# A change to a kernel

A Trainium2 kernel in raw Bass. Each change is traced through the code before it is run; then its result is given, and at the end why.

## The inputs

From the reference program:

~~~python
D_MODEL = 1024
BATCH = 1
SEQ = 512
DEPTH = 2
DEC_BATCH = 8
DEC_SEQ = 1
PAST_LEN = 2048
PAGE_SIZE = 128
MIX_HALF = D_MODEL // 2
SC_WIDTH = MIX_HALF
SC_K = 3
GLA_HEADS = 4
GLA_DV = MIX_HALF // GLA_HEADS
GLA_DK = GLA_DV // 2
GLA_RANK = 16
GLA_TAU = 16.0
GLA_CHUNK = 16
FOX_HEADS = 8
FOX_HD = MIX_HALF // FOX_HEADS
Q_BLOCK = 128
FOX_BIAS_LO = 3.0
FOX_BIAS_HI = 12.0
CF_WIDTH = MIX_HALF
CF_K = 31
D_FF = ((8 * D_MODEL + 3 * 256 - 1) // (3 * 256)) * 256
DN_ALPHA = (2 * DEPTH) ** 0.25
DN_BETA = (8 * DEPTH) ** -0.25
EPS = 1e-5
AB_SPLITS = (SC_WIDTH, SC_WIDTH, SC_WIDTH, GLA_HEADS * GLA_DK, GLA_HEADS * GLA_DK, GLA_HEADS * GLA_DV, GLA_HEADS * GLA_DV, GLA_RANK)
CD_SPLITS = (FOX_HEADS * FOX_HD, FOX_HEADS * FOX_HD, FOX_HEADS * FOX_HD, FOX_HEADS, CF_WIDTH, CF_WIDTH)
F32 = jnp.float32
kernel_name = 'hybrid_conv_gla_fox_conformer_step'
~~~

The reference program's inputs, by name, type and shape:

~~~text
x_prompt: float32 [1, 512, 1024]
x_sample: float32 [8, 1, 1024]
state_conv_a: float32 [8, 2, 512]
state_gla: float32 [8, 4, 64, 128]
cache_k: float32 [160, 128, 8, 64]
cache_v: float32 [160, 128, 8, 64]
cache_logf: float32 [160, 128, 8]
state_conv_d: float32 [8, 30, 512]
page_table: int32 [8, 16]
ab_w_in: float32 [1024, 3088]
ab_conv_w: float32 [3, 512]
gla_w_gate2: float32 [16, 256]
gla_b_gate: float32 [256]
gla_norm_g: float32 [128]
ab_w_out: float32 [1024, 1024]
cd_w_in: float32 [1024, 2568]
fox_b_f: float32 [8]
cf_conv_w: float32 [31, 512]
cf_conv_b: float32 [512]
cf_ln_g: float32 [512]
cf_ln_b: float32 [512]
cd_w_out: float32 [1024, 1024]
ffn_w_in: float32 [2, 1024, 5632]
ffn_w_out: float32 [2, 2816, 1024]
ln_g: float32 [2, 2, 1024]
ln_b: float32 [2, 2, 1024]
~~~

## The kernel

This version passes the check below. Parts that the changes do not touch are left out, as marked.

~~~python
from contextlib import ExitStack
import numpy as np
import concourse.bass as bass
from concourse import mybir
F32 = mybir.dt.float32
F32R = mybir.dt.float32r
BF16 = mybir.dt.bfloat16
I32 = mybir.dt.int32
ALU = mybir.AluOpType
ACT = mybir.ActivationFunctionType
AX = mybir.AxisListType.X
P = 128
D = 1024
KD = D // P
TP = 512
TS = 8
T = TP + TS
# ... lines 18 to 22 left out
KF = DFF // P
HALF_KF = KF // 2
ALPHA = float(4 ** 0.25)
EPS = 1e-5
GUESS = 3
CENTERED = (3, 4, 0, 5, 1, 6, 2, 7)
CENTERED_AT = {4: (0, 1, 2), 5: (3, 4), 6: (5, 6), 7: (7,)}
NEG = -1e30
GC = TP // P
# ... lines 32 to 37 stand in the diff
TILES_CD = 20
AB_V, AB_Q, AB_K, AB_CG, AB_HV, AB_BG, AB_G = 0, 4, 6, 8, 12, 16, 20
CD_Q, CD_K, CD_V, CD_GATE, CD_A = 0, 4, 8, 12, 16
_PARAMS = [("ln_g", 32), ("ln_b", 32), ("conv_a", 12), ("conv_d", 124), ("cf_b", 4), ("cf_g", 4), ("cf_lb", 4),
           ("b_gate", 2), ("norm_g", 1), ("b_f", 1), ("w_gate2", 256), ("w_r", 128), ("w_f", 320)]
PARAM_AT, _n = {}, 0
for _name, _w in _PARAMS:
    PARAM_AT[_name] = _n
    _n += _w
PARAM_COLS = _n
# ... lines 48 to 50 left out
def bass_hybrid_step(nc, A, O):
    with ExitStack() as ctx:
        base = (nc.sbuf_base + 31) // 32 * 32
        def at(name, shape, offset, dt=F32):
            return nc.alloc_sbuf_tensor_at(name, shape, dt, offset=base + offset)
        def sem(name):
            return ctx.enter_context(nc.semaphore(name))
        TB = T * 4
        x = at("x", [P, KD, T], 0)
        o_xs = KD * TB
        xh = at("xh", [P, KD, T], o_xs, F32R)
        xl = at("xl", [P, KD, T], o_xs + KD * TB, F32R)
        o_w = o_xs + 2 * KD * TB
# ... lines 64 to 76 left out
        par = keep("par", [P, PARAM_COLS])
# ... lines 78 to 84 left out
        conv_a_state = keep("conv_a_state", [P, 4, TS, 2])
        tap_t = at("tap_t", [P, 4 - DVE_TILES, TP], small[0])
        o_lf_pages = small[0]
# ... lines 88 to 97 left out
        assert base + small[0] <= nc.sbuf_usable_end, (base + small[0], nc.sbuf_usable_end)
        def par_of(name, w):
            return par[:, PARAM_AT[name]:PARAM_AT[name] + w]
# ... lines 101 to 110 left out
        assert base + small[0] <= nc.sbuf_usable_end, (base + small[0], nc.sbuf_usable_end)
# ... lines 112 to 118 left out
        kwtok = at("kwtok", [P, GC, 256], o_xs)
        gla_s = at("gla_s", [P, GC, 2, P], o_xs + 4096)
        sam_q = at("sam_q", [P, NB, 2, 32], o_xs + 8192)
        sam_copy = at("sam_copy", [P, 512], o_xs + 10240)
# ... lines 123 to 130 left out
        qk = [at("qk0", [P, 2, TP], o_lf_pages), at("qk1", [P, 2, TP], o_gate_t)]
        vsam = at("vsam", [NB, 512], o_rstd)
        pj2 = at("pj2", [P, TILES_CD, T], o_z)
        U_PAD = CF_TAPS - 1
        upad = at("upad", [P, 4, U_PAD + TP], o_z + CD_A * TB)
        o_k = o_z + TILES_CD * TB + 384
        assert 4 * (U_PAD + TP) * 4 <= 4 * TB + 384
        pages = at("pages", [P, 4, 4, 512], o_k)
        o_d = o_k + 32768
        lf_later = at("lf_later", [P, PAGES, 64], o_d)
        frow = [at(f"frow{i}", [40, T], o) for i, o in enumerate((o_gate_t, o_gate_t + TB, o_d + 8448, o_d + 8448 + TB,
                                                                  o_d + 8448 + 2 * TB))]
        squares_d = at("squares_d", [P, 4, T], o_k)
# ... lines 144 to 150 stand in the diff
        grow = at("grow", [P, 512], o_xs + 20480)
        hrow = at("hrow", [P, 512], o_xs + 22528)
        q_st = [at(f"q_st{i}", [P, 512], o) for i, o in enumerate((o_xs + 16384, o_gate_t))]
        v_st = [at(f"v_st{i}", [P, GC, P], o) for i, o in enumerate((o_xs + 18432, o_gate_t + TB))]
        k_st = [at("k_st0", [P, 512], o_xs + 28672), rstd]
        o_hsel = o_d + 8448 + 3968
        assert o_hsel + 4096 <= o_z + zone
        hsel = [at(f"hsel{i}", [P, 2, 512], o) for i, o in enumerate((o_xs + 24576, o_hsel))]
        score_rows = at("score_rows", [P, 512], o_d + 8448 + TB)
        v_rows = at("v_rows", [P, 512], o_xs + 30720)
        assert 30720 + 2048 <= 2 * KD * TB
        p_blocks = at("p_blocks", [P, 2, PAGES, 32], o_d + 4352)
        ps = ctx.enter_context(nc.psum_tensor("ps", [P, 8, 512], F32))
# ... lines 164 to 166 left out
        conv_d_in = sem("conv_d_in")
        w_landed = [sem(f"w_landed{i}") for i in range(RAW)]
        w_rounded = sem("w_rounded")
        w_rest = sem("w_rest")
        slot_used = sem("slot_used")
        x_hi = sem("x_hi")
        x_split = sem("x_split")
        acc_free = [sem(f"acc_free{i}") for i in range(2)]
        dve_own = sem("dve_own")
        act_own = sem("act_own")
        pool_own = sem("pool_own")
        setup = sem("setup")
        ln_in = sem("ln_in")
        ln_first = sem("ln_first")
        ln_guess = sem("ln_guess")
        ln_part = sem("ln_part")
        ln_added = sem("ln_added")
        ln_middle = sem("ln_middle")
        ln_squared = sem("ln_squared")
        ln_sum = sem("ln_sum")
        ln_centered = sem("ln_centered")
        ln_sq = sem("ln_sq")
        ln_var = sem("ln_var")
        ln_veps = sem("ln_veps")
        ln_std = sem("ln_std")
        ln_scaled = sem("ln_scaled")
        ln_out = sem("ln_out")
# ... lines 194 to 211 left out
        f_sum, f_pre, f_log, f_done, later_in, later_sum, decay_ready, rows_used, q_staged, ks_copied, kt_done, p_staged, v_masked = (
            sem(n) for n in ("f_sum", "f_pre", "f_log", "f_done", "later_in", "later_sum", "decay_ready", "rows_used", "q_staged", "ks_copied",
                          "kt_done", "p_staged", "v_masked"))
        fox_staged, s_ready, neg_max, exp_done, p_ready, p_turned, pt_copied, pv_done, o_evac = (
            sem(n) for n in ("fox_staged", "s_ready", "neg_max", "exp_done", "p_ready", "p_turned", "pt_copied", "pv_done", "o_evac"))
        self_in, self_sum = sem("self_in"), sem("self_sum")
        page_in = [sem(f"page_in{i}") for i in range(4)]
        lf_in = sem("lf_in")
# ... lines 220 to 226 stand in the diff
        for name, slots, tiles in (("ab_in", 24, 24), ("ab_out", 8, 8), ("f0_in", 44, 44), ("f0_out", 16, 8),
                                   ("cd_in", 20, 20), ("cd_out", 8, 8), ("f1_in", 44, 44), ("f1_out", 16, 8)):
            PH[name] = (s0, slots, t0, tiles)
            s0, t0 = s0 + slots, t0 + tiles
        SLOTS = s0
        BLOCKS = {"f0_out": HALF_KF, "f1_out": HALF_KF}
        def halves(ap):
            return ap.rearrange("p (h n) -> p h n", h=2)
        @block.sync
        def _(sp):
            for c in range(2):
                sp.dma_start(x[:, 4 * c:4 * c + 4, :], A["xt"][:, 4 * c:4 * c + 4, :]).then_inc(x_in, 16)
            sp.dma_start(par[:], A["params"]).then_inc(par_in, 16)
# ... lines 240 to 291 left out
            def values(b):
                for half in range(2):
                    page_slots(A["cache_v"], b * PAGES + 8 * half, [b * 4 + (32 + 2 * half), b * 4 + (33 + 2 * half)])
# ... lines 295 to 297 left out
            sp.dma_start(ext_d[:, :, :, 0:CF_TAPS - 1], A["conv_d_state"]).then_inc(conv_d_in, 16)
# ... lines 299 to 305 left out
            for c in range(4):
                sp.wait_ge(ln_out, 3 * KD + 4 + 2 * c + 2)
# ... lines 308 to 311 left out
        def _(act):
            own = [0]
            def link(ins):
                own[0] += 1
                ins.then_inc(act_own, 1)
                act.wait_ge(act_own, own[0])
# ... lines 318 to 365 left out
            def split_rows(src, k):
                nc.scalar.activation(xh[:, k, :], src, ACT.Copy).then_inc(x_hi, 1)
            def normalise_d():
                g, b = par_of("cf_g", 4), par_of("cf_lb", 4)
                base = LN_BASE[D_LN]
                for k in range(4):
                    act.wait_ge(ln_centered, base + k + 1)
                    nc.scalar.activation(squares_d[:, k, :], pj2[:, CD_GATE + k, :], ACT.Square).then_inc(ln_sq, 1)
                act.wait_ge(ln_veps, D_LN + 1)
                nc.scalar.activation(rstd[:], rstd[:], ACT.Sqrt, bias=eps_c[:, 0:1]).then_inc(ln_std, 1)
                for k in range(4):
# ... lines 377 to 382 stand in the diff
                    for i in CENTERED_AT.get(m, ()):
                        act.wait_ge(ln_centered, base + i + 1)
                        if i >= 2:
                            act.wait_ge(ln_added, 6 * of_d + i - 1)
                        nc.scalar.activation((gate_t if i == 0 else hid_t)[:], x[:, CENTERED[i], :], ACT.Square).then_inc(ln_sq, 1)
                return after_tile
            def product_and_squares(name, idx):
                after_tile = squares_of(idx)
                if name in BLOCKS:
# ... lines 392 to 394 left out
            def normalise_x(idx, split):
                at_g, at_b = (PARAM_AT[n] + 8 * LN_OF[idx] for n in ("ln_g", "ln_b"))
                base = LN_BASE[idx]
# ... lines 398 to 400 left out
                nc.scalar.activation(rstd[:], rstd[:], ACT.Sqrt, bias=eps_c[:, 0:1], scale=1.0 / D).then_inc(ln_std, 1)
                for k in range(KD + 1):
                    if k < KD:
                        act.wait_ge(ln_scaled, base + k + 1)
                        nc.scalar.activation(x[:, k, :], x[:, k, :], ACT.Identity, bias=par[:, at_b + k:at_b + k + 1],
                                             scale=par[:, at_g + k:at_g + k + 1]).then_inc(ln_out, 1)
                    if k > 0 and split:
                        act.wait_ge(ln_out, base + k)
                        split_rows(x[:, k - 1, :], k - 1)
# ... lines 410 to 427 left out
            for k in range(KD):
                act.wait_ge(x_in, 32)
                split_rows(x[:, k, :], k)
# ... lines 431 to 434 left out
            def linear_attention(i):
                if i == 0:
                    act.wait_ge(z_sum, 1)
                    for t in range(2):
                        last = nc.scalar.activation(halves(zpre[:, t, :]), ps[:, 4 + 2 * t:6 + 2 * t, 0:HT], ACT.Identity,
                                                    bias=par[:, PARAM_AT["b_gate"] + t:PARAM_AT["b_gate"] + t + 1])
# ... lines 441 to 443 left out
                    nc.scalar.activation(zexp[:], zexp[:], ACT.Ln, bias=1.0).then_inc(z_log, 1)
# ... lines 445 to 490 left out
            for k in range(4):
                split_rows(pj[:, AB_HV + k, :], k)
            for h in range(4):
                act.wait_ge(y_ab, h + 1)
                split_rows(gla_o[:, h, :], 4 + h)
# ... lines 496 to 500 left out
            def forget_gates():
                act.wait_ge(f_sum, 1)
                link(nc.scalar.activation(halves(frow[0][:]), ps[0:40, 4:6, 0:HT], ACT.Identity,
                                          bias=par[0:40, PARAM_AT["b_f"]:PARAM_AT["b_f"] + 1]))
                link(nc.scalar.activation(frow[1][:], frow[0][:], ACT.Abs))
                link(nc.scalar.activation(frow[1][:], frow[1][:], ACT.Exp, scale=-1.0))
                nc.scalar.activation(frow[2][:], frow[1][:], ACT.Ln, bias=1.0).then_inc(f_log, 1)
# ... lines 508 to 521 left out
            nc.scalar.activation(pj2[:, CD_GATE:CD_GATE + 4, :], pj2[:, CD_GATE:CD_GATE + 4, :], ACT.Sigmoid).then_inc(d_sig, 1)
            act.wait_ge(s_shifted, 1)
            nc.scalar.activation(s_all[:], s_all[:], ACT.Exp).then_inc(p_all, 1)
            def exps(i, u):
# ... lines 526 to 529 left out
                nc.scalar.activation(prob[:, u % 2, 0:P * (tt + 1)], ps[:, u % 2, 0:P * (tt + 1)], ACT.Exp,
                                     bias=tiny[:, u % 2:u % 2 + 1], accum_out=tiny[:, 2 + u % 2:3 + u % 2]).then_inc(exp_done, 1)
# ... lines 532 to 538 left out
            def stage(hp, at_):
                i, one = hp
                pair = i * 2 + one
                if at_ == 1:
                    nc.scalar.activation(q_st[one][:], pj2[:, bass.ds(pair, 1), 0:TP].rearrange("p o n -> p (o n)"),
                                         ACT.Copy, scale=64 ** -0.5)
                elif at_ == 0:
                    nc.scalar.activation(k_st[one][:, 0:TP], pj2[:, bass.ds(pair + CD_K, 1), 0:TP].rearrange("p o n -> p (o n)"),
# ... lines 547 to 554 left out
            act.wait_ge(v_tok, 2)
            with act.Fori(0, 2) as i:
                act.wait_ge(pv_done, i * 16 + 2)
                for part in range(5):
                    stage((i, 0), part)
                exps(i, 0)
                for u in range(16):
                    if u < 15:
                        exps(i, u + 1)
# ... lines 564 to 579 stand in the diff
            product("f1_in", gate_up("f1_in"))
            product_and_squares("f1_out", 4)
            normalise_x(4, False)
        @block.gpsimd
        def _(pool):
            def rest(n, j, b):
                pool.wait_ge(w_rounded, n + 1)
                nc.gpsimd.tensor_tensor(wl[:, j % SPLIT, 0:b * P], raw[:, j, 0:b * P],
                                        wh[:, j % SPLIT, 0:b * P].bitcast(F32), ALU.subtract).then_inc(w_rest, 1)
# ... lines 589 to 615 left out
            def hidden(name):
                m0 = 0 if name == "f0_in" else 22
                def tile(i, j):
                    if j % 2 == 1:
                        m = i * 2 + j // 2
                        pool.wait_ge(hid_hi, m0 + m + 1)
                        nc.gpsimd.tensor_tensor(hl[:, bass.ds(m, 1), :].rearrange("p o n -> p (o n)"), hid_t[:],
                                                hh[:, bass.ds(m, 1), :].rearrange("p o n -> p (o n)").bitcast(F32),
                                                ALU.subtract).then_inc(hid_split, 1)
                return tile
            def squares_added(name, idx):
                base, of_d = LN_BASE[idx], LN_OF[idx]
                def after_tile(m):
                    for i in CENTERED_AT.get(m, ()):
                        if 1 <= i < KD - 1:
                            pool.wait_ge(ln_sq, base + i + 1)
                            if i > 1:
                                pool.wait_ge(ln_added, 6 * of_d + i - 1)
                            nc.gpsimd.tensor_tensor(gate_t[:], gate_t[:], hid_t[:], ALU.add).then_inc(ln_added, 1)
# ... lines 635 to 638 left out
            def x_rest(lo):
                for k in range(KD):
                    pool.wait_ge(x_hi, lo + k + 1)
                    nc.gpsimd.tensor_tensor(xl[:, k, :], x[:, k, :], xh[:, k, :].bitcast(F32), ALU.subtract).then_inc(x_split, 1)
# ... lines 643 to 663 left out
            x_rest(3 * KD)
            product("cd_in")
            pool.wait_ge(acc_free[1], PH["cd_in"][2] // 2 + 10 + 1)
            pool.wait_ge(acc_free[0], PH["cd_in"][2] // 2 + 10 + 1)
            pool.dma_start(O["kt"], pj2[:, CD_K:CD_K + 4, :]).then_inc(out_sent, 16)
            pool.dma_start(O["vt"], pj2[:, CD_V:CD_V + 4, :]).then_inc(out_sent, 16)
            pool.wait_ge(f_done, 1)
            pool.dma_start(O["logf"], frow[2][0:8, :]).then_inc(logf_sent, 16)
            pool.wait_ge(u_ready, 1)
# ... lines 673 to 679 stand in the diff
                for t in range(DVE_TILES, 4):
                    nc.gpsimd.tensor_tensor(tap_t[:, t - DVE_TILES, :], upad[:, t, bass.ds(j, TP)],
                                            wd[:, t, bass.ds(j, 1)].to_broadcast([P, TP]), ALU.mult).then_inc(tap_product, 1)
                pool.wait_ge(tap_product, j * POOL_TILES)
# ... lines 684 to 692 stand in the diff
            squares_added("f1_out", 4)
        @block.tensor
        def _(pe):
            pe.sem_inc(slot_used, SPLIT)
            pe.sem_inc(p_turned, 2)
            pe.sem_inc(pv_done, 2)
            pe.sem_inc(pages_free, 4)
            pe.sem_inc(pv_all, 1)
# ... lines 701 to 706 left out
            def product(name, split=None, idx=None, behind_first=None, behind_tile=None, behind_body=None):
                s, slots, t, _ = PH[name]
                def body(i, first_slots=False, behind=None):
                    for j in range(4):
# ... lines 711 to 722 left out
                        else:
                            pe.wait_ge(acc_free[j % 2], t // 2 + i * 2 + j // 2 + 1)
                            out = [ps[:, 2 * (j % 2) + h, 0:HT] for h in range(2)]
                            for k in range(KD):
                                if first_slots and j == 0:
                                    pe.wait_ge(x_split, split + k + 1)
                                mm = three(out, j % 2, k, k, xh, xl, k == 0, k == KD - 1)
# ... lines 730 to 748 left out
                if idx is not None:
                    half = slots // 8
                    if start < half:
                        with pe.Fori(start, half) as i:
# ... lines 753 to 757 left out
                    start = half
                with pe.Fori(start, slots // 4) as i:
                    body(i)
            def sums(idx):
                j, base = LN_OF[idx], LN_BASE[idx]
                pe.wait_ge(ln_part, j + 1)
                nc.tensor.matmul(ps[:, 6, 0:HT], ones, rstd[:, 0:HT], start=True, stop=False)
                nc.tensor.matmul(ps[:, 7, 0:HT], ones, rstd[:, HT:T], start=True, stop=False)
                pe.wait_ge(ln_centered, base + KD)
                nc.tensor.matmul(ps[:, 6, 0:HT], ones, x[:, KD - 1, 0:HT], start=False, stop=True)
                nc.tensor.matmul(ps[:, 7, 0:HT], ones, x[:, KD - 1, HT:T], start=False, stop=True).then_inc(ln_sum, 1)
                pe.wait_ge(ln_added, 6 * j + 6)
                nc.tensor.matmul(ps[:, 4, 0:HT], ones, gate_t[:, 0:HT], start=True, stop=False)
                nc.tensor.matmul(ps[:, 5, 0:HT], ones, gate_t[:, HT:T], start=True, stop=False)
                pe.wait_ge(ln_sq, base + KD)
                nc.tensor.matmul(ps[:, 4, 0:HT], ones, hid_t[:, 0:HT], start=False, stop=True)
# ... lines 774 to 780 stand in the diff
                                              start=k == 0, stop=k == 3)
                mm.then_inc(ln_sum, 1)
                for k in range(4):
                    pe.wait_ge(ln_sq, base + k + 1)
                    for h in range(2):
                        mm = nc.tensor.matmul(ps[:, 6 + h, 0:HT], ones, squares_d[:, k, HT * h:HT * h + HT],
                                              start=k == 0, stop=k == 3)
                mm.then_inc(ln_var, 1)
            pe.wait_ge(par_in, 32)
            pe.wait_ge(x_in, 32)
            for h in range(2):
                for k in range(KD):
                    a = PARAM_AT["w_r"] + 16 * k
                    mm = nc.tensor.matmul(ps[0:16, 4 + h, 0:HT], par[:, a:a + 16], x[:, k, HT * h:HT * h + HT],
                                          start=k == 0, stop=k == KD - 1)
            mm.then_inc(r_sum, 1)
            def level_scores(l):
                half = P >> (l + 1)
# ... lines 799 to 801 left out
                for u in range(GC * 4):
# ... lines 803 to 806 left out
                    out = ps[:, bank, 64 * place:64 * place + 64].rearrange("p (n b) -> p n b", b=half)
                    mm = nc.tensor.matmul(out, rows, rows.rearrange("p (n b) -> p n b", b=2 * half)[:, :, half:],
# ... lines 809 to 820 left out
            def linear_attention(i):
                if i == 0:
                    pe.wait_ge(r_copied, 1)
                    for t in range(2):
                        for h in range(2):
                            a = PARAM_AT["w_gate2"] + P * t
                            mm = nc.tensor.matmul(ps[:, 4 + 2 * t + h, 0:HT], par[0:16, a:a + P], r_t[:, HT * h:HT * h + HT],
# ... lines 828 to 853 left out
            def sample_values(part):
                for b in range(4 * part, 4 * part + 4):
                    mm = nc.tensor.matmul(ps[:, b % 4, :], ident[0:NB, b:b + 1].to_broadcast([NB, P]), vsam[:],
# ... lines 857 to 906 left out
            for h in range(4):
# ... lines 908 to 910 left out
                mm = nc.tensor.matmul(ps[0:TS, 5, 16 + h:17 + h], rms_sq[:, h, TP:T], ones[:, 0:1], start=True, stop=True)
            mm.then_inc(rms_sum, 1)
            pe.wait_ge(rms_root, 1)
            for h in range(4):
                for c in range(GC):
                    at_ = GC * h + c
                    nc.tensor.matmul(ps[:, 4 + h, P * c:P * c + P], small_c[:, at_:at_ + 1].to_broadcast([P, P]), ident,
                                     start=True, stop=True)
                mm = nc.tensor.matmul(ps[:, 3, TS * h:TS * h + TS], small_c[0:TS, 16 + h:17 + h].to_broadcast([TS, P]),
                                      ident[0:TS, 0:TS], start=True, stop=True)
# ... lines 921 to 926 left out
            def forget_logits():
                for h in range(2):
                    for k in range(KD):
                        a = PARAM_AT["w_f"] + 40 * k
                        mm = nc.tensor.matmul(ps[0:40, 4 + h, 0:HT], par[:, a:a + 40], x[:, k, HT * h:HT * h + HT],
# ... lines 932 to 939 left out
            def key_slots(i, j, first):
# ... lines 941 to 959 left out
                if first and j == 1:
                    pe.wait_ge(later_in, 1)
                    for h in range(2):
# ... lines 963 to 967 left out
                        mm = nc.tensor.matmul(out.rearrange("p (g n) -> p g n", g=8), ones[0:8, :],
                                              small_b[0:8, None, :].to_broadcast([8, 8, 64]), start=False, stop=True)
# ... lines 970 to 974 left out
            for c in range(GC):
                for h in range(4):
                    mm = nc.tensor.transpose(ps[:, c, P * h:P * h + P], pj2[:, CD_V + h, P * c:P * c + P], ident)
# ... lines 978 to 1005 left out
            def outputs(i, u):
# ... lines 1007 to 1009 left out
                if u % 8 == 0:
                    pe.wait_ge(o_evac, i * 2 + (one + 1))
# ... lines 1012 to 1051 left out
        def _(dve):
            own = [0]
            V = nc.vector
            def link(ins):
                own[0] += 1
                ins.then_inc(dve_own, 1)
                dve.wait_ge(dve_own, own[0])
            for free in (acc_free[0], acc_free[1], hid_ready, o_evac):
# ... lines 1060 to 1070 left out
            def residual_and_center(name, idx):
                s, slots, t, tiles = PH[name]
                j, base = LN_OF[idx], LN_BASE[idx]
                done = 0
                for m in range(tiles):
                    dve.wait_ge(slot_used, SPLIT + s + (m + 1) * slots // tiles)
                    V.scalar_tensor_tensor(out=halves(x[:, m, :]), in0=halves(x[:, m, :]), scalar=ALPHA, in1=acc(m),
                                           op0=ALU.mult, op1=ALU.add).then_inc(acc_free[m % 2], 1)
                    if m > 0:
                        dve.wait_ge(acc_free[m % 2], (t + m) // 2 + 2)
                    if m == 1:
                        dve.wait_ge(acc_free[0], t // 2 + 2)
                        link(V.tensor_tensor(rstd[:], x[:, 0, :], x[:, 1, :], ALU.add))
                    elif m == 2:
                        V.tensor_tensor(rstd[:], rstd[:], x[:, 2, :], ALU.add).then_inc(ln_first, 1)
# ... lines 1086 to 1088 left out
                    if m >= 4:
                        first = done
                        while done < (3, 5, 7, 8)[m - 4]:
                            k = CENTERED[done]
                            V.scalar_tensor_tensor(out=halves(x[:, k, :]), in0=ps[:, 4:6, 0:HT], scalar=-1.0 / (P * GUESS),
                                                   in1=halves(x[:, k, :]), op0=ALU.mult, op1=ALU.add).then_inc(ln_centered, 1)
                            done += 1
                        if m < 7:
                            dve.wait_ge(ln_centered, base + done)
                            if m == 4:
                                link(V.tensor_tensor(rstd[:], x[:, CENTERED[0], :], x[:, CENTERED[1], :], ALU.add))
                                first = 2
                            for i in range(first, done):
                                last = V.tensor_tensor(rstd[:], rstd[:], x[:, CENTERED[i], :], ALU.add)
# ... lines 1103 to 1106 left out
            def normalise_x(idx):
                base = LN_BASE[idx]
                dve.wait_ge(ln_squared, LN_OF[idx] + 1)
                def center(k):
                    return V.scalar_tensor_tensor(out=halves(x[:, k, :]), in0=ps[:, 6:8, 0:HT], scalar=-1.0 / D,
                                                  in1=halves(x[:, k, :]), op0=ALU.mult, op1=ALU.add).then_inc(ln_middle, 1)
                center(0)
                dve.wait_ge(ln_var, idx + 1)
                V.scalar_tensor_tensor(out=halves(rstd[:]), in0=halves(rstd[:]), scalar=-1.0 / D, in1=ps[:, 4:6, 0:HT],
                                       op0=ALU.mult, op1=ALU.add).then_inc(ln_veps, 1)
# ... lines 1117 to 1124 left out
            def rest_rows(src, lo):
                for k in range(KD):
                    dve.wait_ge(x_hi, lo + k + 1)
                    V.tensor_tensor(xl[:, k, :], src(k), xh[:, k, :].bitcast(F32), ALU.subtract).then_inc(x_split, 1)
            def normalise_d():
                idx, n = D_LN, 4
                def src(k):
                    return pj2[:, CD_GATE + k, :]
                dve.wait_ge(ln_sum, idx + 1)
# ... lines 1134 to 1139 stand in the diff
                link(V.reciprocal(rstd[:], rstd[:]))
                dve.wait_ge(ln_centered, LN_BASE[idx] + n)
                for k in range(n):
                    V.tensor_tensor(src(k), src(k), rstd[:], ALU.mult).then_inc(ln_scaled, 1)
            def x_rows(k):
                return x[:, k, :]
            def hidden(name):
                s, _, _, _ = PH[name]
                m0 = 0 if name == "f0_in" else 22
# ... lines 1149 to 1158 left out
            rest_rows(x_rows, 0)
# ... lines 1160 to 1164 left out
            link(V.scalar_tensor_tensor(out=loga[:], in0=zpre[:], scalar=0.0, in1=zexp[:], op0=ALU.min, op1=ALU.subtract))
            V.tensor_scalar(loga[:], loga[:], 1.0 / 16.0, None, ALU.mult).then_inc(log_a, 1)
            dve.wait_ge(log_a, 1)
            for t in range(2):
                last = V.tensor_tensor_scan(gcum[:, t, :], scan_on, loga[:, t, 0:TP], 0.0, ALU.mult, ALU.add)
# ... lines 1170 to 1175 left out
            def level_diff(l):
                half = P >> (l + 1)
                g = gcum[:].rearrange("p t (n b) -> p (t n) b", b=2 * half)
                d = gdiff[:, l % 2].rearrange("p t (n b) -> p (t n) b", b=2 * half)
                mid = g[:, :, half - 1:half].to_broadcast([P, 2 * TP // (2 * half), half])
                V.tensor_tensor(d[:, :, half:], g[:, :, half:], mid, ALU.subtract)
                V.tensor_tensor(d[:, :, 0:half], mid, g[:, :, 0:half], ALU.subtract).then_inc(lv_diff, 1)
            def level_qk(l):
                half = P >> (l + 1)
                def by_block(ap):
                    return ap.rearrange("p t (n b) -> p t n b", b=2 * half)
# ... lines 1187 to 1191 left out
                V.tensor_tensor(o[:, :, :, half:], q[:, :, :, half:], d[:, :, :, half:], ALU.mult)
                V.tensor_tensor(o[:, :, :, 0:half], k[:, :, :, 0:half], d[:, :, :, 0:half], ALU.mult).then_inc(lv_qk, 1)
            def level_keep(l):
                half = P >> (l + 1)
# ... lines 1196 to 1198 left out
                out = attn[:].rearrange("p u (n b) -> p u n b", b=2 * half)[:, :, :, half:]
                mask = imask[:, None, 64 * l:64 * l + 64].to_broadcast([P, 16, 64]).rearrange("p u (n b) -> p u n b", b=half)
                bank = 4 + 2 * (l % 2)
                V.copy_predicated(out, mask, ps[:, bank:bank + 2, :].rearrange("p k (u n b) -> p (k u) n b", u=8, b=half))\
# ... lines 1203 to 1214 left out
            U, Y = AB_CG, AB_HV
            wa = par_of("conv_a", 12).rearrange("p (t j) -> p t j", j=3)
            def conv_a(part):
                if part == 0:
                    link(V.tensor_tensor(pj[:, U:U + 4, :], pj[:, U:U + 4, :], pj[:, Y:Y + 4, :], ALU.mult))
                elif part == 1:
                    for t in range(4):
                        last = V.tensor_scalar(pj[:, Y + t, :], pj[:, U + t, :], wa[:, t, 2:3], None, ALU.mult)
                    link(last)
                else:
                    s = part - 1
                    for t in range(4):
                        V.scalar_tensor_tensor(out=pj[:, Y + t, s:TP], in0=pj[:, U + t, 0:TP - s], scalar=wa[:, t, 2 - s:3 - s],
                                               in1=pj[:, Y + t, s:TP], op0=ALU.mult, op1=ALU.add)
                        last = V.scalar_tensor_tensor(out=pj[:, Y + t, TP:T], in0=conv_a_state[:, t, :, 2 - s],
                                                      scalar=wa[:, t, 2 - s:3 - s], in1=pj[:, Y + t, TP:T],
                                                      op0=ALU.mult, op1=ALU.add)
                    link(last)
            for i in range(2, 6):
# ... lines 1234 to 1242 left out
                if i == 3:
                    dve.wait_ge(sam_decay, 1)
                    V.tensor_tensor(gla_s0[:], gla_s0[:],
                                    tiny[:].rearrange("p (a b) -> p b a", a=2)[:, :, :, None].to_broadcast([P, NB, 2, P]),
# ... lines 1247 to 1252 left out
                if i == 4:
                    dve.wait_ge(lv_qk, LEVELS)
                    V.tensor_tensor(gdiff[:, 0].rearrange("p t (n b) -> p (t n) b", b=P),
                                    g4[:, :, P - 1:P].to_broadcast([P, 8, P]), g4, ALU.subtract).then_inc(kw_diff, 1)
# ... lines 1257 to 1259 left out
            for part in range(2):
# ... lines 1261 to 1263 left out
                V.copy_predicated(attn[:].rearrange("p (h u) t -> p h u t", h=2)[:, :, 4 * part:4 * part + 4, :],
                                  imask[:, None, None, 64 * LEVELS:64 * LEVELS + P].to_broadcast([P, 2, 4, P]),
                                  ps[:, bank:bank + 2, :].rearrange("p k (u t) -> p k u t", u=4)).then_inc(lv_kept, 1)
            link(V.memset(sam_q[:], 0.0))
            for b in range(NB):
                dve.wait_ge(vb_sum, b // 4 + 1)
                for h2 in range(2):
                    r = slice(64 * h2, 64 * h2 + 64)
                    last = V.tensor_tensor(gla_kv[r, b], ps[r, b % 4, :].rearrange("p (a c v) -> p a c v", a=2, c=2)[:, :, h2, :],
                                           pj[r, AB_K:AB_K + 2, TP + b:TP + b + 1].to_broadcast([64, 2, P]), ALU.mult)
                if b % 4 == 3:
                    last.then_inc(vb_used, 1)
            for c in range(GC):
# ... lines 1277 to 1279 left out
                for hp in range(2):
                    for h2 in range(2):
# ... lines 1282 to 1285 left out
                        else:
                            last = V.scalar_tensor_tensor(out=gla_s[r, c, hp, :], in0=gla_s[r, c - 1, hp, :],
                                                          scalar=gdiff[r, 1, hp, P * c + P - 1:P * c + P], in1=src,
                                                          op0=ALU.mult, op1=ALU.add)
# ... lines 1290 to 1296 left out
            link(V.tensor_tensor(gla_s0[:], gla_s0[:], gla_kv[:], ALU.add))
# ... lines 1298 to 1301 left out
            V.tensor_copy(conv_a_state[:, :, :, 1], pj[:, U:U + 4, TP:T]).then_inc(conv_a_ready, 1)
            dve.wait_ge(rms_sum, 1)
            V.tensor_scalar(small_c[:, 0:16], ps[:, 5, 0:16], 1.0 / P, EPS, ALU.mult, ALU.add)
            V.tensor_scalar(small_c[0:TS, 16:20], ps[0:TS, 5, 16:20], 1.0 / P, EPS, ALU.mult, ALU.add).then_inc(rms_eps, 1)
# ... lines 1306 to 1309 left out
            for k in range(4):
                dve.wait_ge(x_hi, KD + k + 1)
                V.tensor_tensor(xl[:, k, :], pj[:, AB_HV + k, :], xh[:, k, :].bitcast(F32), ALU.subtract).then_inc(x_split, 1)
            dve.wait_ge(rms_cast, 1)
            V.scalar_tensor_tensor(out=gla_o[:, :, TP:T], in0=gla_o[:, :, TP:T], scalar=par_of("norm_g", 1),
                                   in1=ps[:, 3, 0:4 * TS].rearrange("p (h b) -> p h b", h=4), op0=ALU.mult, op1=ALU.mult)
            for h in range(4):
                V.scalar_tensor_tensor(out=gla_o[:, h, 0:TP], in0=gla_o[:, h, 0:TP], scalar=par_of("norm_g", 1), in1=ps[:, 4 + h, :],
                                       op0=ALU.mult, op1=ALU.mult).then_inc(y_ab, 1)
            for h in range(4):
                dve.wait_ge(x_hi, KD + 5 + h)
                V.tensor_tensor(xl[:, 4 + h, :], gla_o[:, h, :], xh[:, 4 + h, :].bitcast(F32), ALU.subtract).then_inc(x_split, 1)
# ... lines 1322 to 1330 left out
            for g in range(PAGES - 3, -1, -1):
                link(V.tensor_tensor(lf_later[:, g, :], lf_later[:, g + 1, :], lfp[:, g + 1, :], ALU.add))
            copy_tiles("cd_in", pj2, 0, 4)
            for j in range(2):
                dve.wait_ge(acc_free[j], PH["cd_in"][2] // 2 + 2 + 1)
            for h2 in range(2):
                r = slice(64 * h2, 64 * h2 + 64)
                last = V.tensor_scalar(qblk[r, :, :, h2], pj2[r, CD_Q:CD_Q + 4, TP:T], 64 ** -0.5, None, ALU.mult)
# ... lines 1339 to 1347 left out
            link(V.tensor_scalar(t4, e, 1.0, None, ALU.add))
            link(V.scalar_tensor_tensor(out=t5, in0=t4, scalar=-1.0, in1=e, op0=ALU.add, op1=ALU.subtract))
            link(V.reciprocal(t4, t4))
            link(V.tensor_tensor(t5, t5, t4, ALU.mult))
            link(V.tensor_tensor(t5, t5, lf, ALU.subtract))
            link(V.scalar_tensor_tensor(out=lf, in0=z, scalar=0.0, in1=t5, op0=ALU.min, op1=ALU.add))
            dve.sem_inc(f_done, 1)
            link(V.tensor_tensor(small_b[0:8, :].rearrange("p (b h) -> p b h", h=8),
                                 lf[0:8, TP:T][:, :, None].to_broadcast([8, NB, 8]),
                                 ident[0:8, None, 0:8].to_broadcast([8, NB, 8]), ALU.mult))
            dve.sem_inc(later_in, 1)
            link(V.memset(t4[:, 0:TP], 1.0))
            V.tensor_tensor_scan(t5[:, 0:TP], t4[:, 0:TP], lf[:, 0:TP], 0.0, ALU.mult, ALU.add).then_inc(f_done, 1)
            def add_decay(b):
                dve.wait_ge(kt_done, b + 1)
                one = bass.ds(b, 1)
                V.tensor_tensor(s_all[:, one, :, 0:PAGES].rearrange("p o h (s g) -> p (o h) s g", s=4),
                                ps[:, 6, :].rearrange("p (s g c) -> p c s g", s=4, g=4)[:, 0:8],
                                decay[:, one].rearrange("p o h (s g) -> p (o h) s g", s=4), ALU.add).then_inc(s_ready_all, 1)
            def tiles_and_keys(i, first=False, last=False):
                for j in range(4):
                    copy_tile("cd_in", pj2, i * 4 + j, j)
# ... lines 1370 to 1386 left out
            V.tensor_tensor(small_a[:].rearrange("p (a b c) -> p a b c", a=4, b=NB), qblk[:],
                            pj2[:, CD_K:CD_K + 4, TP:T][:, :, :, None].to_broadcast([P, 4, NB, 2]), ALU.mult).then_inc(self_in, 1)
# ... lines 1389 to 1400 left out
            V.tensor_reduce(small_a[:], sa, AX, ALU.max).then_inc(m_turned, 1)
            link(V.memset(p_blocks[:], 0.0))
            dve.wait_ge(m_turned, 2)
            link(V.tensor_reduce(small_c[0:64, 0:1], ps[0:64, 5, 0:P], AX, ALU.max))
            V.tensor_scalar(small_b[0:64, :], ident[0:64, 0:64], small_c[0:64, 0:1], None, ALU.mult).then_inc(m_diag, 1)
            dve.wait_ge(m_cast, 1)
            V.tensor_tensor(sa, sa, ps[:, 6, 0:64][:, :, None].to_broadcast([P, 64, PAGES + 1]), ALU.subtract).then_inc(s_shifted, 1)
            dve.wait_ge(d_sig, 1)
            U = CD_GATE
            wd = par_of("conv_d", 4 * CF_TAPS).rearrange("p (t j) -> p t j", j=CF_TAPS)
            link(V.tensor_tensor(pj2[:, U:U + 4, :], pj2[:, U:U + 4, :], pj2[:, CD_A:CD_A + 4, :], ALU.mult))
            V.memset(upad[:, :, 0:U_PAD], 0.0)
# ... lines 1413 to 1419 stand in the diff
            link(V.reciprocal(small_d[:], ps[:, 7, 0:64]))
            dve.wait_ge(v_tok, 2)
            def unit_max(i, u):
                tt = u % 4
                dve.wait_ge(s_ready, i * 16 + (u + 1))
                V.tensor_reduce(tiny[:, u % 2:u % 2 + 1], ps[:, u % 2, 0:P * (tt + 1)], AX, ALU.max, negate=True).then_inc(neg_max, 1)
            def evacuate(i, one):
                dve.wait_ge(pv_done, i * 16 + (8 * one + 10))
                V.tensor_copy(pj2[:, bass.ds(i * 2 + one, 1), 0:TP].rearrange("p o n -> p (o n)"), ps[:, 4, :]).then_inc(o_evac, 1)
# ... lines 1429 to 1432 left out
            TAPS = (CF_TAPS - 1) // 2
            o0 = own[0]
            with dve.Fori(0, 2) as i:
# ... lines 1436 to 1438 left out
                for u in range(16):
# ... lines 1440 to 1447 left out
                    if u > 0:
                        j = i * TAPS + u
                        dve.wait_ge(d_tap, DVE_TILES * u + i * (DVE_TILES * TAPS))
                        for t in range(DVE_TILES):
                            V.scalar_tensor_tensor(out=pj2[:, U + t, 0:TP], in0=upad[:, t, bass.ds(j, TP)],
                                                   scalar=wd[:, t, bass.ds(j, 1)], in1=pj2[:, U + t, 0:TP],
                                                   op0=ALU.mult, op1=ALU.add).then_inc(d_tap, 1)
                    if tt == 3:
                        b = u // 4
                        dve.wait_ge(pages_free, i * 16 + (4 * b + 40))
                        dve.wait_ge(pv_all, i * 4 + (b + 1))
                        V.tensor_tensor(v_rows[:].rearrange("p (h d) -> p h d", h=8),
                                        ps[:, 5 + 2 * (b % 2), :].rearrange("p (h d) -> p h d", h=8),
                                        pick[:, :, None].to_broadcast([P, 8, 64]), ALU.mult).then_inc(v_masked, 1)
                        if b < 2:
                            stage_p(i, b + 2)
                    if u == 8:
# ... lines 1465 to 1474 stand in the diff
                r = slice(64 * h2, 64 * h2 + 64)
                def of(ap):
                    return ap.rearrange("p (b a c) -> p a b c", b=NB, a=4)[:, :, :, h2]
                past = ps[r, 6, 0:32].rearrange("p (b a) -> p a b", a=4)
                acc_o = small_a[r, 0:32].rearrange("p (a b) -> p a b", a=4)
                link(V.tensor_tensor(acc_o, of(ps[r, 6, 64:128]), pj2[r, CD_V:CD_V + 4, TP:T], ALU.mult))
                link(V.tensor_tensor(acc_o, acc_o, past, ALU.add))
# ... lines 1482 to 1488 stand in the diff
            residual_and_center("f1_out", 4)
            normalise_x(4)
D_LN = 2
LN_BASE = [0, 8, 16, 20, 28]
LN_OF = [0, 1, None, 2, 3]
NEXT = {"ab_in": "ab_out", "ab_out": "f0_in", "f0_in": "f0_out", "f0_out": "cd_in", "cd_in": "cd_out",
        "cd_out": "f1_in", "f1_in": "f1_out", "f1_out": None}
OUT_AB = 4
OUT_CD = 8
_OUTS = {
    "y": (P, KD, T), "conv_a_p": (P, 4, 2), "conv_a_s": (P, 4, TS, 2), "gla_p": (P, 2, P), "gla_s": (P, NB, 2, P),
    "kt": (P, 4, T), "vt": (P, 4, T), "logf": (8, T), "conv_d_p": (P, 4, 30), "conv_d_s": (P, 4, TS, 30),
# ... lines 1501 to 1507 left out
def _constants():
# ... lines 1509 to 1520 left out
    for l in range(LEVELS):
        half = P >> (l + 1)
        t = i[(i % (2 * half)) >= half]
        s = i[:, None]
        m[:, 64 * l:64 * l + 64] = (s // (2 * half) == t // (2 * half)) & (s % (2 * half) < half)
    m[:, 64 * LEVELS:] = np.eye(P)
    return c, m
def kernel(x_prompt, x_sample, state_conv_a, state_gla, cache_k, cache_v, cache_logf, state_conv_d, page_table,
# ... lines 1529 to 1550 left out
    par = np.zeros((P, PARAM_COLS), np.float32)
    def put(name, a, rows=slice(0, P)):
        a = np.asarray(a)
        a = a.reshape(a.shape[0], -1)
        par[rows, PARAM_AT[name]:PARAM_AT[name] + a.shape[1]] = a
# ... lines 1556 to 1559 left out
    put("cf_b", _chunks(arr(cf_conv_b)))
# ... lines 1561 to 1572 left out
    arrays["params"] = par
    arrays["consts"], arrays["imask"] = _constants()
    arrays["table"] = arr(page_table).astype(np.int32).reshape(1, -1)
    arrays["conv_a_state"] = arr(state_conv_a).reshape(TS, 2, 4, P).transpose(3, 2, 0, 1)
    arrays["conv_d_state"] = arr(state_conv_d).reshape(TS, 30, 4, P).transpose(3, 2, 0, 1)
# ... lines 1578 to 1603 left out
    return (y[None, :TP], y[TP:, None], conv_a_p, conv_a_s, gla_p, gla_s,
            heads(kt[:TP], (1, TP)), heads(kt[TP:], (TS, 1)), heads(vt[:TP], (1, TP)), heads(vt[TP:], (TS, 1)),
            np.ascontiguousarray(lf[None, :TP]), np.ascontiguousarray(lf[TP:, None]), conv_d_p, conv_d_s)
~~~

## The check

Each version is built for the chip and then run in the instruction-level simulator with its race detector on. The run must end, and the outputs must be finite and agree with the reference within bounds. A version can fail by a data race, a semaphore race, a deadlock, NaN or inf, wrong values, a read of memory that it has not written, or a refusal by the build. The simulator fills memory that was never written with NaN and refuses most reads of bytes that still belong to an earlier tile.

## Change 1, to the kernel above

~~~diff
--- before.py
+++ after.py
@@ -32,6 +32,7 @@
 LEVELS = 7
 CF_TAPS = 31
 DVE_TILES = 3
+D_SAMPLE_STEPS = 8
 RAW = 4
 SPLIT = 2
 TILES_AB = 24
@@ -144,7 +145,7 @@
         s_all = at("s_all", [P, NB, 8, PAGES + 1], o_k + 32768)
         decay = at("decay", [P, NB, 8, PAGES], o_k + 32768 + 4352)
         ext_d = at("ext_d", [P, 4, TS, 31], o_k + 32768 + 8448)
-        prod_d = at("prod_d", [P, 4, TS, 31], o_xs + 8192)
+        prod_d = at("prod_d", [P, 4, TS, 31], o_lf_pages)
         vtok2 = at("vtok2", [P, GC, 512], o_xs)
         prob = at("prob", [P, 2, 512], o_xs + 8192)
         prob_t = at("prob_t", [P, 2, 512], o_xs + 12288)
@@ -220,7 +221,7 @@
         pages_free = sem("pages_free")
         s_ready_all, m_turned, m_diag, m_cast, s_shifted, p_all, l_part, l_sum, pv_all, self_cast = (
             sem(n) for n in ("s_ready_all", "m_turned", "m_diag", "m_cast", "s_shifted", "p_all", "l_part", "l_sum", "pv_all", "self_cast"))
-        d_sig, u_ready, d_tap, tap_product, pool_tap, d_u, y_cd = (sem(n) for n in ("d_sig", "u_ready", "d_tap", "tap_product", "pool_tap", "d_u", "y_cd"))
+        d_sig, u_ready, d_tap, tap_product, pool_tap, d_sampled, y_cd = (sem(n) for n in ("d_sig", "u_ready", "d_tap", "tap_product", "pool_tap", "d_sampled", "y_cd"))
         block = ctx.enter_context(nc.Block())
         PH = {}
         s0 = t0 = 0
@@ -377,6 +378,9 @@
                     act.wait_ge(ln_scaled, base + k + 1)
                     nc.scalar.activation(pj2[:, CD_GATE + k, :], pj2[:, CD_GATE + k, :], ACT.Silu,
                                          bias=b[:, k:k + 1], scale=g[:, k:k + 1]).then_inc(ln_out, 1)
+                for k in range(4):
+                    act.wait_ge(ln_out, base + k + 1)
+                    split_rows(pj2[:, CD_GATE + k, :], 4 + k)
             def squares_of(idx):
                 base, of_d = LN_BASE[idx], LN_OF[idx]
                 def after_tile(m):
@@ -564,16 +568,10 @@
                     pt_copy(i, u)
                     if u < 5:
                         stage((i, 1), u)
-            act.wait_ge(d_u, 1)
-            act.wait_ge(pool_tap, CF_TAPS * (4 - DVE_TILES))
+            act.wait_ge(y_cd, 1)
             for k in range(4):
-                nc.scalar.activation(pj2[:, CD_GATE + k, :], pj2[:, CD_GATE + k, :], ACT.Identity,
-                                     bias=par[:, PARAM_AT["cf_b"] + k:PARAM_AT["cf_b"] + k + 1]).then_inc(ln_in, 1)
+                split_rows(pj2[:, k, :], k)
             normalise_d()
-            act.wait_ge(ln_out, 2 * KD + 4)
-            act.wait_ge(y_cd, 1)
-            for k in range(KD):
-                split_rows(pj2[:, k if k < 4 else CD_GATE + k - 4, :], k)
             product_and_squares("cd_out", 3)
             normalise_x(3, True)
             act.wait_ge(out_sent, 16 * OUT_CD)
@@ -673,7 +671,8 @@
             wd = par_of("conv_d", 4 * CF_TAPS).rearrange("p (t j) -> p t j", j=CF_TAPS)
             POOL_TILES = 4 - DVE_TILES
             for t in range(DVE_TILES, 4):
-                nc.gpsimd.tensor_scalar(pj2[:, CD_GATE + t, 0:TP], upad[:, t, 0:TP], wd[:, t, 0:1], None, ALU.mult)\
+                nc.gpsimd.tensor_scalar(pj2[:, CD_GATE + t, 0:TP], upad[:, t, 0:TP], wd[:, t, 0:1],
+                                        par_of("cf_b", 4)[:, t:t + 1], ALU.mult, ALU.add)\
                     .then_inc(pool_tap, 1)
             with pool.Fori(1, CF_TAPS) as j:
                 pool.wait_ge(pool_tap, j * POOL_TILES)
@@ -684,9 +683,25 @@
                 for t in range(DVE_TILES, 4):
                     nc.gpsimd.tensor_tensor(pj2[:, CD_GATE + t, 0:TP], pj2[:, CD_GATE + t, 0:TP], tap_t[:, t - DVE_TILES, :],
                                             ALU.add).then_inc(pool_tap, 1)
-            pool.wait_ge(d_u, 1)
+            U = CD_GATE
+            pool.wait_ge(conv_d_in, 16)
+            pool.wait_ge(pool_tap, CF_TAPS * POOL_TILES)
+            nc.gpsimd.tensor_copy(ext_d[:, :, :, CF_TAPS - 1], pj2[:, U:U + 4, TP:T]).then_inc(d_sampled, 1)
+            pool.wait_ge(d_sampled, 1)
             pool.dma_start(O["conv_d_p"], upad[:, :, TP:TP + CF_TAPS - 1]).then_inc(out_sent, 16)
             pool.dma_start(O["conv_d_s"], ext_d[:, :, :, 1:CF_TAPS]).then_inc(out_sent, 16)
+            nc.gpsimd.tensor_tensor(prod_d[:], ext_d[:], wd[:, :, None, :].to_broadcast([P, 4, TS, CF_TAPS]), ALU.mult)\
+                .then_inc(d_sampled, 1)
+            n, step = CF_TAPS, 2
+            while n > 1:
+                half = n // 2
+                pool.wait_ge(d_sampled, step)
+                nc.gpsimd.tensor_tensor(prod_d[:, :, :, 0:half], prod_d[:, :, :, 0:half], prod_d[:, :, :, n - half:n], ALU.add)\
+                    .then_inc(d_sampled, 1)
+                n, step = n - half, step + 1
+            pool.wait_ge(d_sampled, step)
+            nc.gpsimd.tensor_tensor(pj2[:, U:U + 4, TP:T], prod_d[:, :, :, 0], par_of("cf_b", 4)[:, :, None].to_broadcast([P, 4, TS]),
+                                    ALU.add).then_inc(d_sampled, 1)
             squares_added("cd_out", 3)
             x_rest(5 * KD)
             product("f1_in", hidden("f1_in"))
@@ -774,7 +789,9 @@
                 nc.tensor.matmul(ps[:, 5, 0:HT], ones, hid_t[:, HT:T], start=False, stop=True).then_inc(ln_var, 1)
             def sums_d():
                 base = LN_BASE[D_LN]
-                pe.wait_ge(ln_in, 4)
+                pe.wait_ge(d_tap, CF_TAPS * DVE_TILES)
+                pe.wait_ge(pool_tap, CF_TAPS * (4 - DVE_TILES))
+                pe.wait_ge(d_sampled, D_SAMPLE_STEPS)
                 for h in range(2):
                     for k in range(4):
                         mm = nc.tensor.matmul(ps[:, 4 + h, 0:HT], ones, pj2[:, CD_GATE + k, HT * h:HT * h + HT],
@@ -1134,6 +1151,9 @@
                 for k in range(n):
                     V.scalar_tensor_tensor(out=halves(src(k)), in0=ps[:, 4:6, 0:HT], scalar=-1.0 / (P * n),
                                            in1=halves(src(k)), op0=ALU.mult, op1=ALU.add).then_inc(ln_centered, 1)
+                for k in range(4):
+                    dve.wait_ge(x_hi, 4 * KD + k + 1)
+                    V.tensor_tensor(xl[:, k, :], pj2[:, k, :], xh[:, k, :].bitcast(F32), ALU.subtract).then_inc(x_split, 1)
                 dve.wait_ge(ln_var, idx + 1)
                 V.tensor_scalar(halves(rstd[:]), ps[:, 6:8, 0:HT], 1.0 / (P * n), None, ALU.mult).then_inc(ln_veps, 1)
                 dve.wait_ge(ln_std, idx + 1)
@@ -1413,7 +1433,8 @@
             link(V.tensor_copy(upad[:, :, U_PAD:U_PAD + TP], pj2[:, U:U + 4, 0:TP]))
             dve.sem_inc(u_ready, 1)
             for t in range(DVE_TILES):
-                V.tensor_scalar(pj2[:, U + t, 0:TP], upad[:, t, 0:TP], wd[:, t, 0:1], None, ALU.mult).then_inc(d_tap, 1)
+                V.tensor_scalar(pj2[:, U + t, 0:TP], upad[:, t, 0:TP], wd[:, t, 0:1], par_of("cf_b", 4)[:, t:t + 1],
+                                ALU.mult, ALU.add).then_inc(d_tap, 1)
             dve.wait_ge(p_all, 1)
             V.tensor_reduce(small_c[:], sa, AX, ALU.add).then_inc(l_part, 1)
             dve.wait_ge(l_sum, 1)
@@ -1465,10 +1486,6 @@
                         evacuate(i, 0)
                 evacuate(i, 1)
             own[0] += 32
-            dve.wait_ge(conv_d_in, 16)
-            link(V.tensor_copy(ext_d[:, :, :, CF_TAPS - 1], pj2[:, U:U + 4, TP:T]))
-            link(V.tensor_tensor(prod_d[:], ext_d[:], wd[:, :, None, :].to_broadcast([P, 4, TS, CF_TAPS]), ALU.mult))
-            V.tensor_reduce(pj2[:, U:U + 4, TP:T], prod_d[:], AX, ALU.add).then_inc(d_u, 1)
             dve.wait_ge(self_cast, 1)
             dve.wait_ge(pv_all, NB + 1)
             for h2 in range(2):
@@ -1482,7 +1499,9 @@
                 last = V.tensor_tensor(pj2[r, CD_Q:CD_Q + 4, TP:T], acc_o, of(small_d[r, :]), ALU.mult)
             last.then_inc(y_cd, 1)
             normalise_d()
-            rest_rows(lambda k: pj2[:, k if k < 4 else CD_GATE + k - 4, :], 4 * KD)
+            for k in range(4):
+                dve.wait_ge(x_hi, 4 * KD + 5 + k)
+                V.tensor_tensor(xl[:, 4 + k, :], pj2[:, CD_GATE + k, :], xh[:, 4 + k, :].bitcast(F32), ALU.subtract).then_inc(x_split, 1)
             residual_and_center("cd_out", 3)
             normalise_x(3)
             hidden("f1_in")
~~~

### Trace

Step 1. The hunks in order.
- `D_SAMPLE_STEPS = 8` is new.
- `prod_d` moves from `o_xs + 8192` to `o_lf_pages`.
- Semaphore `d_u` is replaced by `d_sampled`.
- ACT `normalise_d` gains four `split_rows` into `xh[4..7]`. ACT's tail drops the `d_u` and `pool_tap` waits, the bias pass and `ln_in`; it waits `y_cd`, then splits `pj2[0..3]` into `xh[0..3]`.
- Pool's first tap adds `cf_b`. Pool takes over the `ext_d` copy, the product and a halving sum.
- PE `sums_d` swaps `ln_in >= 4` for `d_tap`, `pool_tap` and `d_sampled`.
- DVE `normalise_d` gains `xl[0..3]`, and `xl[4..7]` follow it. DVE's first tap adds the bias. DVE's sample block with `d_u` is removed.

Step 2. Is there room for `prod_d` in its new place? It takes 4·8·31·4 = 3968 bytes. `qk0` takes 2·512·4 = 4096 bytes at the same offset, so the range is already addressed. `tap_t` covers its first 2048 bytes. Pool's last read of `tap_t` precedes `pool.wait_ge(pool_tap, CF_TAPS * POOL_TILES)`, which is 31. The name `o_lf_pages` suggests that the log-f pages live there; DVE reads `lfp` in the `lf_later` loop, before `u_ready`, and Pool is behind `pool.wait_ge(u_ready, 1)`. The other tensors placed in lines 88 to 97 are left out. No conflict shows in the printed lines.

Step 3. Does the halving sum cover 31 taps? For n=31, half is 15 and [0:15] += [16:31], leaving 16. Then n=16 adds [8:16], n=8 adds [4:8], n=4 adds [2:4] and n=2 adds [1:2]. Each `in1` is disjoint from the output. Counts: copy 1, product 2, five halvings 3 to 7, with waits at 2, 3, 4, 5 and 6. `step` ends at 7, the final wait is 7 and the bias add gives 8, which equals `D_SAMPLE_STEPS`. The Trainium skill's GPSIMD page warns about cross-core reads in consecutive Pool instructions. Here every operation stays in its own partitions and also waits.

Step 4. Are Pool's inputs ready? `ext_d` columns 0..29 come from the SP DMA, met by `conv_d_in >= 16`. Column 30 comes from `pj2[:, U:U+4, TP:T]`, written by a linked DVE multiply before `u_ready`. The output DMA follows `d_sampled >= 1`. Pool touches SBUF only. Two fp32 pointer scalars in `tensor_scalar` share one dtype. The access patterns have at most three free dimensions. The bias is added once per element: prompt columns in tap 0 of every tile, sample columns in the last Pool add.

Step 5. Tap counts. DVE tap 0 gives 3. For i=0, u=1 waits 3 and u=15 waits 45; i=1, u=1 waits 48, after 3+45. The total is 3 + 2·15·3 = 93 = `CF_TAPS * DVE_TILES`. Pool reaches 31. PE's three waits can all be met, and all four tiles have their data when they are read.

Step 6. Splits. ACT raises `x_hi` from 32: `xh[0..3]` give 33..36 and `xh[4..7]` give 37..40. DVE waits `4 * KD + k + 1` = 33..36, then `4 * KD + 5 + k` = 37..40. Inside `normalise_d`, DVE waits for `x_hi` 33..36, which ACT raises before entering its own `normalise_d`, after `y_cd`. DVE raised `y_cd` earlier. No cycle. `x_split` rises in row order, as before.

Step 7. Can the early `xh[0..3]` write at `o_xs`..+8320 hit `prob` while PE reads it? `y_cd` follows `evacuate(1, 1)`, which waits `pv_done >= 16 + 18 = 34`, the last output unit, and it also follows `pv_all >= NB + 1`. The TensorE page says that matmuls complete in program order, so those reads are over. `xl[0..3]` at +16640..24960 covers the end of `q_st0`, plus `v_st0`, `grow`, `hrow` and part of `hsel0`. DVE writes there after the same waits.

Step 8. What did the removed `ln_in` wait order besides the bias? The old chain was PE `ln_in >= 4`, ACT `d_u >= 1`, then DVE's reduce, which stood after the whole attention loop including `evacuate(i, 1)`. The first PE writes behind it are `ps[:, 4 + h, 0:HT]`, banks 4 and 5.

Bank 4 is what evacuation reads: `V.tensor_copy(pj2[...], ps[:, 4, :])`. In the last trip, i=1, DVE goes through u=15: three tap operations bring `d_tap` to 93, then comes the `v_masked` operation, then `evacuate(1, 1)` waits `pv_done >= 34` and copies bank 4. The tap increment therefore comes before that copy. Does `d_tap >= 93` cover it? No, the copy is later on DVE.

Step 9. Do the other waits cover it? `pool_tap` comes from Pool's own taps, gated by `u_ready`. `d_sampled` follows `pool_tap` and `conv_d_in`. Neither waits for `o_evac` or `y_cd`. PE's last sample-value work needs the final `v_masked`, which DVE also issues before `evacuate(1, 1)`. The printed `o_evac` wait is in `outputs`: for i=1, one=1 it is 1·2+2 = 4. With the initial increment, 4 means three evacuations; the fourth would need 5. No printed line waits for 5. Lines 1012 to 1051 are left out, so a wait there cannot be excluded, but the old code had no need of one.

Step 10. Consequence: the `start=True` matmul on columns 0..259 of bank 4 is unordered against DVE's read of columns 0..511 of that bank. The PSUM page makes two engines on one bank and quadrant a collision; if PE wins entirely, the last head pair is overwritten. Pool's slow chain may space them in time, but that is not an order.

Step 11. Banks 5, 6 and 7. The b=2 `v_rows` read of bank 5 precedes the last taps, so `d_tap` covers it. PE writes banks 6 and 7 after `ln_sq`, which follows `ln_centered`, and DVE raises that after its `y_cd` block. These close.

Step 12. Weighing. Counts, bias, tree, split order and buffer reuse hold. The one fault found is the lost order between the final bank 4 evacuation and `sums_d`. The forecast is a data race on PSUM bank 4, with the residual doubt resting on the unseen PE lines.

Verdict before the run: it fails with a data race (chance of passing: 29 in 100).

### Result

The version failed with a data race.

~~~text
PsumBankConflict: PSUM bank conflict (core 0): DVE READ(ps) and the earlier PE WRITE(ps) both use PSUM bank 4, partitions 0-31, and nothing orders them: the earlier instruction is PE instruction #6971 and engine DVE is only synchronized with PE instructions through #6963.
Prior Instruction I-8485 :  PE Matmult out=[dt.float32@ps_set+2048:[[4096, 128], [1, 260]]] in=[dt.float32@pj2_98_set+7800:[[10400, 128], [1, 260]], dt.float32@con_56_set+128:[[1032, 128], [1, 128]]] start_tensor_calc=False stop_tensor_calc=True tile_size=(128, 128) tile_position=(0, 0) 
Current Instruction I-11635 : DVE TensorCopy out=[dt.float32@pj2_98_set:R[DVE_tmp_11642][[10400, 128], [1, 512]]] in=[dt.float32@ps_set+2048:[[4096, 128], [1, 512]]]  update:S[o_evac]++1
~~~

## Trying a fix

Steps 8 to 10 already found this fault. PE #6971 (I-8485) is the 260-column `sums_d` matmul from `pj2` into `ps` bank 4; I-11635 is the DVE copy in `evacuate`, known to follow PE only through #6963. A repair must make `sums_d` wait for the fourth evacuation, `o_evac` at 5.

~~~diff
--- before.py
+++ after.py
@@ -793,4 +793,5 @@
                 pe.wait_ge(pool_tap, CF_TAPS * (4 - DVE_TILES))
                 pe.wait_ge(d_sampled, D_SAMPLE_STEPS)
+                pe.wait_ge(o_evac, 5)
                 for h in range(2):
                     for k in range(4):
~~~

The printed waits in `outputs` start at 1 before any evacuation, so one initial increment plus four copies gives 5, raised by the last bank 4 read itself. That copy needs only `pv_done >= 34`, which PE raises before `sums_d`, so no cycle appears. Bank 5 is covered by `d_tap`, banks 6 and 7 by `ln_sq`. Remaining risks are the left-out initial increment and a hidden overlap on `prod_d` or `xl`; the forecast leans clearly towards passing. Chance of passing: 83 in 100.

The patched version passed the check.

The run confirms that waiting for the fourth evacuation removes the bank 4 conflict and that no second fault shows in the simulator; the patched version was not run on a chip. The patch cures the fault. It gives up only the overlap of the first `sums_d` matmuls with the last evacuation and keeps every line of the change. The forecast names the initial `o_evac` increment as left out, and the pass fits its count of 5.

## Why change 1 failed

The deciding rule is the PSUM page's: two engines on one bank and quadrant must be kept apart. Before the change, the chain from `evacuate(1, 1)` through `d_u` and `ln_in` did that for these lines.

A chip can be harmed (not run). Overlap raises `PSUM_COLLISION` and can spoil the data read. If PE goes first, the copy takes LayerNorm sums in 260 columns of attention output.

The trace in hindsight. The forecast before the first run was right, and by the true cause. Step 8 decided it, by asking what else the removed `ln_in` wait ordered and by placing the copy after the last `d_tap` increment. Step 9 closed the other routes by following `pool_tap`, `d_sampled` and `v_masked` and by counting the `o_evac` waits.

Recounted, these hold: 93 taps, 8 Pool steps, `pv_done` 34, and `xl[0..3]` from 16640 to 24960.

Step 9 rested on left-out PE lines, and its initial `o_evac` increment of 1 on a left-out DVE line. The failing run shows that no hidden wait orders the pair, and the pass of the patched version fits that initial 1. The other tensors in step 2's region stay unseen, but the patched version keeps that placement and passes.

To carry over. When a change replaces a semaphore chain by waits on individual producers, list every earlier access the old chain also ordered, in particular other engines' reads and writes of the PSUM banks the waiting engine writes next. Check that what remains still orders the last such access before that write.
